# A change to a kernel

A Trainium2 kernel in Tile. Each change is traced through the code before it is run; then its result is given, and at the end why.

## The reference

~~~python
import jax, jax.numpy as jnp
from jax import lax
import numpy as np
D_MODEL = 2048
BATCH = 1
SEQ = 512
DEPTH = 1
DEC_BATCH = 1
DEC_SEQ = 256
PAST_LEN = 128
MIX_WIDTH = D_MODEL
F_WIDTH = MIX_WIDTH // 2
F_GROUPS = 8
F_CH = F_WIDTH // F_GROUPS
A_WIDTH = MIX_WIDTH - F_WIDTH
HEAD_DIM = 64
N_Q_HEADS = A_WIDTH // HEAD_DIM
N_KV_HEADS = 4
GQA_GROUP = N_Q_HEADS // N_KV_HEADS
KV_WIDTH = N_KV_HEADS * HEAD_DIM
IN_WIDTH = F_WIDTH + A_WIDTH + 2 * KV_WIDTH
WINDOW = 128
BLOCK = 128
ROPE_THETA = 10000.0
D_FF = 4 * D_MODEL
EPS = 1e-6
NEG_INF = -1e30
kernel_name = "hymba_fnet_swa_encoder"
def rmsnorm(x, g):
    xf = x.astype(jnp.float32)
    y = xf * lax.rsqrt(jnp.mean(xf * xf, axis=-1, keepdims=True) + EPS)
    return (y * g.astype(jnp.float32)).astype(x.dtype)
def rope_tables(seq_len):
    inv_freq = 1.0 / (ROPE_THETA ** (jnp.arange(0, HEAD_DIM, 2, dtype=jnp.float32) / HEAD_DIM))
    pos = jnp.arange(seq_len, dtype=jnp.float32)
    ang = pos[:, None] * inv_freq[None, :]
    ang = jnp.concatenate([ang, ang], axis=-1)
    return jnp.cos(ang), jnp.sin(ang)
def apply_rope(x, cos, sin):
    half = HEAD_DIM // 2
    x1, x2 = x[..., :half], x[..., half:]
    rot = jnp.concatenate([-x2, x1], axis=-1)
    c = cos[None, :, None, :].astype(x.dtype)
    s = sin[None, :, None, :].astype(x.dtype)
    return x * c + rot * s
def fourier_mix(zf, w_f):
    spec = jnp.fft.fft2(zf.astype(jnp.float32), axes=(1, 3), norm='ortho')
    re = spec.real.astype(zf.dtype)
    return jnp.einsum('bsgc,gcd->bsgd', re, w_f)
def window_attention(q, k, v, sink):
    B, S = q.shape[0], q.shape[1]
    nb = S // BLOCK
    qb = q.reshape(B, nb, BLOCK, N_KV_HEADS, GQA_GROUP, HEAD_DIM)
    pad = ((0, 0), (BLOCK, BLOCK), (0, 0), (0, 0))
    kp = jnp.pad(k, pad).reshape(B, nb + 2, BLOCK, N_KV_HEADS, HEAD_DIM)
    vp = jnp.pad(v, pad).reshape(B, nb + 2, BLOCK, N_KV_HEADS, HEAD_DIM)
    kb = jnp.concatenate([kp[:, :-2], kp[:, 1:-1], kp[:, 2:]], axis=2)
    vb = jnp.concatenate([vp[:, :-2], vp[:, 1:-1], vp[:, 2:]], axis=2)
    scale = HEAD_DIM ** -0.5
    s = jnp.einsum('bnqhgd,bnkhd->bnhgqk', qb, kb).astype(jnp.float32) * scale
    blk = jnp.arange(nb)[:, None] * BLOCK
    qpos = blk + jnp.arange(BLOCK)[None, :]
    kpos = blk - BLOCK + jnp.arange(3 * BLOCK)[None, :]
    valid = (jnp.abs(qpos[:, :, None] - kpos[:, None, :]) <= WINDOW) \
        & (kpos >= 0)[:, None, :] & (kpos < S)[:, None, :]
    s = jnp.where(valid[None, :, None, None, :, :], s, NEG_INF)
    sink_l = sink.astype(jnp.float32).reshape(N_KV_HEADS, GQA_GROUP)[None, None, :, :, None, None]
    m = jnp.maximum(jnp.max(s, axis=-1, keepdims=True), sink_l)
    p = jnp.exp(s - m)
    p = p / (jnp.sum(p, axis=-1, keepdims=True) + jnp.exp(sink_l - m))
    o = jnp.einsum('bnhgqk,bnkhd->bnqhgd', p.astype(v.dtype), vb)
    return o.reshape(B, S, N_Q_HEADS, HEAD_DIM)
def hybrid_layer(x, ln_mix_g, w_in, w_fourier, attn_sink, out_norm_fourier_g,
                 out_norm_attn_g, w_out, ln_mlp_g, w_up, w_down):
    B, S, _ = x.shape
    h = rmsnorm(x, ln_mix_g)
    z = h @ w_in
    o1 = F_WIDTH
    o2 = o1 + A_WIDTH
    o3 = o2 + KV_WIDTH
    zf = z[..., :o1].reshape(B, S, F_GROUPS, F_CH)
    q = z[..., o1:o2].reshape(B, S, N_Q_HEADS, HEAD_DIM)
    k = z[..., o2:o3].reshape(B, S, N_KV_HEADS, HEAD_DIM)
    v = z[..., o3:].reshape(B, S, N_KV_HEADS, HEAD_DIM)
    of = fourier_mix(zf, w_fourier).reshape(B, S, F_WIDTH)
    cos, sin = rope_tables(S)
    q = apply_rope(q, cos, sin)
    k = apply_rope(k, cos, sin)
    oa = window_attention(q, k, v, attn_sink).reshape(B, S, A_WIDTH)
    mixed = jnp.concatenate([rmsnorm(of, out_norm_fourier_g), rmsnorm(oa, out_norm_attn_g)], axis=-1)
    x = x + mixed @ w_out
    h = rmsnorm(x, ln_mlp_g)
    u = jax.nn.relu(h @ w_up)
    x = x + (u * u) @ w_down
    return x
def setup_inputs(seed: int = 0) -> dict:
    key = jax.random.key(seed)
    ks = jax.random.split(key, 16)
    f32 = jnp.float32
    nrm = lambda k, shape, s: jax.random.normal(k, shape, f32) * s
    return {
        'x_prompt': nrm(ks[0], (BATCH, SEQ, D_MODEL), 1.0),
        'x_sample': nrm(ks[1], (DEC_BATCH, DEC_SEQ, D_MODEL), 1.0),
        'ln_mix_g': 1.0 + nrm(ks[2], (DEPTH, D_MODEL), 0.02),
        'w_in': nrm(ks[3], (DEPTH, D_MODEL, IN_WIDTH), D_MODEL ** -0.5),
        'w_fourier': nrm(ks[4], (DEPTH, F_GROUPS, F_CH, F_CH), F_CH ** -0.5),
        'attn_sink': nrm(ks[5], (DEPTH, N_Q_HEADS), 0.5),
        'out_norm_fourier_g': 1.0 + nrm(ks[6], (DEPTH, F_WIDTH), 0.02),
        'out_norm_attn_g': 1.0 + nrm(ks[7], (DEPTH, A_WIDTH), 0.02),
        'w_out': nrm(ks[8], (DEPTH, MIX_WIDTH, D_MODEL), MIX_WIDTH ** -0.5),
        'ln_mlp_g': 1.0 + nrm(ks[9], (DEPTH, D_MODEL), 0.02),
        'w_up': nrm(ks[10], (DEPTH, D_MODEL, D_FF), D_MODEL ** -0.5),
        'w_down': nrm(ks[11], (DEPTH, D_FF, D_MODEL), D_FF ** -0.5),
        'ln_final_g': 1.0 + nrm(ks[12], (D_MODEL,), 0.02),
    }
def trunk(x, ln_mix_g, w_in, w_fourier, attn_sink, out_norm_fourier_g,
          out_norm_attn_g, w_out, ln_mlp_g, w_up, w_down, ln_final_g):
    for l in range(DEPTH):
        x = hybrid_layer(x, ln_mix_g[l], w_in[l], w_fourier[l], attn_sink[l],
                         out_norm_fourier_g[l], out_norm_attn_g[l], w_out[l],
                         ln_mlp_g[l], w_up[l], w_down[l])
    return rmsnorm(x, ln_final_g)
def reference(x_prompt, x_sample, ln_mix_g, w_in, w_fourier, attn_sink,
              out_norm_fourier_g, out_norm_attn_g, w_out, ln_mlp_g, w_up,
              w_down, ln_final_g):
    y_prompt = trunk(x_prompt, ln_mix_g, w_in, w_fourier, attn_sink, out_norm_fourier_g,
                     out_norm_attn_g, w_out, ln_mlp_g, w_up, w_down, ln_final_g)
    y_sample = trunk(x_sample, ln_mix_g, w_in, w_fourier, attn_sink, out_norm_fourier_g,
                     out_norm_attn_g, w_out, ln_mlp_g, w_up, w_down, ln_final_g)
    return (y_prompt, y_sample)
_drawn_inputs = setup_inputs
def setup_inputs(seed=0):
    import zlib
    import numpy as np
    out = dict(_drawn_inputs(seed))
    spreads = {}
    factors = {'attn_sink': 8.0,
     'out_norm_fourier_g': 5.141,
     'out_norm_attn_g': 5.351,
     'ln_mlp_g': 3.671,
     'ln_final_g': 2.914}
    for name, (base, spread) in spreads.items():
        noise = np.random.default_rng([zlib.crc32(name.encode()), seed]).standard_normal(out[name].shape)
        drawn = base * np.exp(spread * noise) if base else spread * noise
        out[name] = __import__('jax').numpy.asarray(drawn.astype(out[name].dtype))
    for name, factor in factors.items():
        out[name] = (out[name] * factor).astype(out[name].dtype)
    return out
~~~

## The kernel

This version passes the check below. Parts that the changes do not touch are left out, as marked.

~~~python
import heapq
import math
from contextlib import ExitStack
import numpy as np
import concourse.bass as bass
import concourse.tile as tile
from concourse import mybir
from concourse._compat import with_exitstack
F32 = mybir.dt.float32
F32R = mybir.dt.float32r
BF16 = mybir.dt.bfloat16
AF = mybir.ActivationFunctionType
ALU = mybir.AluOpType
AX = mybir.AxisListType
PSUM = bass.MemoryType.PSUM
DRAM = bass.MemoryType.DRAM
P = 128
D = 2048
SEQ = 512
DSEQ = 256
T = SEQ + DSEQ
NM = T // P
# ... lines 23 to 27 left out
NKV = 4
# ... lines 29 to 31 left out
HALF = T // 2
NEG = -1e30
@with_exitstack
def hybrid_encoder(ctx: ExitStack, tc: tile.TileContext, a: dict):
# ... lines 36 to 40 left out
    wpool = ctx.enter_context(tc.tile_pool(name="wpool", bufs=1))
# ... lines 42 to 49 left out
    def stat(name, w=NM):
        return cpool.tile([P, w], F32, tag=name, name=name)
    def split(hi, lo, src, scale=None):
        if scale is None:
            nc.scalar.activation(hi, src, AF.Copy)
            nc.vector.tensor_tensor(out=lo, in0=src, in1=f32(hi), op=ALU.subtract)
        else:
            nc.scalar.activation(hi, src, AF.Copy, scale=scale)
            nc.vector.scalar_tensor_tensor(
                out=lo, in0=src, scalar=scale, in1=f32(hi), op0=ALU.mult, op1=ALU.subtract
# ... lines 60 to 64 left out
    def wsplit(raw, g=None):
        hi = wpool.tile(raw.shape, F32R, tag="wh", name="wh", bufs=4)
        lo = wpool.tile(raw.shape, F32R, tag="wl", name="wl", bufs=4)
        if g is None:
            split(hi[:], lo[:], raw[:])
        else:
            for i in range(raw.shape[1]):
                split(hi[:, i, :], lo[:, i, :], raw[:, i, :], g(i))
        return hi, lo
# ... lines 74 to 88 left out
    zf_d = [dpool.tile([P, T], F32, tag=f"zf{i}", name=f"zf{i}") for i in range(FG)]
    zs_d = [dpool.tile([2 * P, T], F32, tag=f"zs{i}", name=f"zs{i}") for i in range(2)]
    kr_d = dpool.tile([4 * P, T], F32, tag="k", name="k")
    qr_d = [[dpool.tile([2 * P, T], F32, tag=f"q{c}{i}", name=f"q{c}{i}") for c in "hl"] for i in range(NKV)]
    of_d = dpool.tile([FG * P, T], F32, tag="of", name="ofd")
    oa_d = [dpool.tile([NH * HD, P], F32, tag=f"oa{i}", name=f"oad{i}") for i in range(NM)]
    y1_d = [[dpool.tile([P, 512], F32, tag=f"y1_{m}_{n}", name=f"y1_{m}_{n}") for n in range(4)] for m in range(NM)]
    x1_d = [[dpool.tile([P, 512], F32, tag=f"x1_{m}_{n}", name=f"x1_{m}_{n}") for n in range(4)] for m in range(NM)]
    w1_d = {x: [[dpool.tile([P, 4, 256], F32, tag=f"{x}{g}{e}", name=f"{x}{g}{e}") for e in range(2)] for g in range(2)] for x in ("s1", "s2")}
    b11_d = [dpool.tile([P, 8, HALF], F32, tag=f"b11{o}", name=f"b11{o}") for o in "hl"]
    s_d = [[dpool.tile([P, 2, HALF], F32, tag=f"s{i}_{j}", name=f"sd{i}_{j}") for j in range(NFF // 4)] for i in range(7)]
# ... lines 100 to 102 left out
    ssx, ssy = stat("ssx", NM * 4), stat("ssy", NM * 4)
# ... lines 104 to 106 left out
    def scale_rows(tmp_pool, ps, g, bufs=None):
# ... lines 108 to 111 left out
    def transpose_scale_split(ps, tmp_pool, src, g, hi, lo, bufs=None):
        transpose4(ps, src)
        split(hi, lo, scale_rows(tmp_pool, ps, g, bufs)[:])
# ... lines 115 to 148 left out
    vhl = vp.tile([P, NM, NKV, 2, HD], F32R, tag="vhl", name="vhl")
    edge(vp)
    kctx = ExitStack()
    with ExitStack() as ph:
        hp = ph.enter_context(tc.tile_pool(name="hp", bufs=1, reuse_waits="tile"))
        pp = ph.enter_context(tc.tile_pool(name="pp1", bufs=4, space=PSUM))
        xr = [[hp.tile([P, 8, HALF], F32, tag=f"xr{k}{t}", name=f"xr{k}{t}") for t in range(2)] for k in range(2)]
        xs = [hp.tile([P, 2, 8, HALF], F32R, tag=f"xs{i}", name=f"xs{i}") for i in range(2)]
        rb = hp.tile([P, T], F32, tag="rb", name="rb")
# ... lines 158 to 163 left out
        def load7(n):
# ... lines 165 to 168 left out
            for i, x in enumerate(terms7.get(s, (s,))[:2]):
# ... lines 170 to 203 left out
        def product7(n):
# ... lines 205 to 208 left out
            if e == 0 and opens:
                for r in range(2):
                    ps7[bank, g, r] = pp.tile([P, 512], F32, **(dict(tag="f", bufs=4) if bank == "Y" and 2 * g + r < 4 else dict(tag="ps", bufs=4)), name="p7")
# ... lines 212 to 242 left out
        def xsum(out, x, y, e):
            nc.vector.tensor_tensor(out=part(out, e), in0=part(x, e), in1=part(y, e), op=ALU.subtract)
        def xhigh(hi, x, e):
            nc.scalar.activation(part(hi, e), part(x, e), AF.Copy)
        def xlow(lo, x, hi, e):
            nc.vector.tensor_tensor(out=part(lo, e), in0=part(x, e), in1=f32(part(hi, e)), op=ALU.subtract)
        (b11, b12), (b21, b22) = [[x[:] for x in row] for row in xr]
# ... lines 250 to 253 left out
        def difference(e):
            fx["d"] = hq["p"].tile([P, 4, HALF], F32, tag="d7", name="d7")[:]
            xsum(fx["d"], b22, b12, e)
# ... lines 257 to 265 left out
        def step(at, n, fn):
            at.setdefault(n, []).append(fn)
        for e in range(2):
            step(high_at, e, lambda e=e: xhigh(h1, b11, e))
            step(low_at, e, lambda e=e: xlow(l1, b11, h1, e))
            step(low_at, 2 + e, lambda e=e: xsum(b11, b22, b11, e))
            step(high_at, 4 + e, lambda e=e: xhigh(h0, b11, e))
            step(low_at, 4 + e, lambda e=e: xlow(l0, b11, h0, e))
# ... lines 274 to 276 left out
            step(low_at, 11 + e, lambda e=e: xsum(b11, b21, b11, e))
            step(high_at, 12 + e, lambda e=e: xhigh(h0, b11, e))
            step(low_at, 13 + e, lambda e=e: xlow(l0, b11, h0, e))
# ... lines 280 to 283 left out
            step(high_at, 18 + e, lambda e=e: xhigh(fx["h12"], b12, e))
            step(low_at, 18 + e, lambda e=e: xlow(fx["l12"], b12, fx["h12"], e))
            step(high_at, 20 + e, lambda e=e: xhigh(h0, b21, e))
            step(low_at, 20 + e, lambda e=e: xlow(l0, b21, h0, e))
        step(low_at, 22, first_block)
        hq = {}
        with tc.tile_pool(name="xp", bufs=2, reuse_waits="tile") as xp:
            wv = [xp.tile([P, 4, 256], F32, tag="raw", name="raw", bufs=4) for _ in range(4)]
            places = xs[1][:].rearrange("p o k t -> p (o k t)").rearrange("p (r o i t) -> p r o i t", r=6, o=2, i=4)
            places = [places[:, i] for i in range(6)]
            places += [xp.tile([P, 2, 4, P], F32R, tag="vt", name="vt", bufs=2)[:] for _ in range(2)]
            xhl = {}
            def load_x(m):
                xt = xp.tile([P, D], F32, tag="xt", name=f"xt{m}", bufs=3)
                if m < 2:
                    for q in range(4):
                        qs = slice(q * 512, (q + 1) * 512)
                        nc.sync.dma_start(xt[:, qs], x_rows(m)[:, qs])
                else:
                    nc.sync.dma_start(xt[:], x_rows(m))
                return xt
            def row_norm(m, xt):
                nc.scalar.activation(xt[:], xt[:], AF.Square, accum_out=ss0[:, m : m + 1])
                rsqrt_of(r0[:, m : m + 1], ss0[:, m : m + 1], D, 1, nc.gpsimd)
            def v_proj(m, between=None):
                pv = pp.tile([P, 512], F32, tag="f", bufs=4, name="pv")
                high = [(0, 0, j) for j in range(4)]
                low = [(1, 0, j) for j in range(4)], [(0, 1, j) for j in range(4)]
                if between is not None:
                    seq = [x for pair in zip(high, low[0]) for x in pair] + low[1]
# ... lines 314 to 321 stand in the diff
                            start=(n == 0 and i == 0), stop=(n == 11 and i == 3),
                        )
                pg = pv[:, :256].rearrange("p (g d) -> p g d", g=NKV)
                return lambda: split(vhl[:, m, :, 0, :], vhl[:, m, :, 1, :], pg, r0[:, m : m + 1])
            def row_scale(m):
                dg = xp.tile([P, P], F32, tag="dg", name="dg", bufs=1)
                nc.gpsimd.tensor_scalar(
                    out=dg[:], in0=ident[:], scalar1=r0[:, m : m + 1], scalar2=1.0, op0=ALU.mult, op1=ALU.mult
                )
                pb = pp.tile([P, 512], F32, tag="f", bufs=4, name="pb")
                nc.tensor.matmul(pb[:, :P], ones[:], dg[:], start=True, stop=True)
                nc.scalar.copy(rb[:, m * P : (m + 1) * P], pb[:, :P])
            def load_wv(j):
                nc.sync.dma_start(wv[j][:], w_in[:, 4 * j : 4 * j + 4, IN_W - 256 :])
            gt = xp.tile([2 * 32, P], F32, tag="gt", name="gt", bufs=1)
            def load_gains(r, *names, queue=nc.sync):
                for x in names:
                    n = a[x].shape[0] // P
                    queue.dma_start(gt[r : r + n, :], a[x].rearrange("(k p) -> k p", p=P))
                    r += n
            def gains(r, n, c0):
                pg = pp.tile([P, 512], F32, tag="f", bufs=4, name="pg")
                nc.tensor.transpose(pg[:, :n], gt[r : r + n, :], ident[r : r + n, r : r + n])
                nc.vector.tensor_scalar(out=gall[:, c0 : c0 + n], in0=pg[:, :n], scalar1=1.0, scalar2=None, op0=ALU.mult)
            with tc.manual_schedule(engines={mybir.EngineType.SP}):
                nc.scalar.dma_start(ident[:], a["c_ident"])
                load_gains(0, "ln_mix_g", queue=nc.scalar)
                xts = [load_x(0)]
                for j in range(4):
# ... lines 351 to 359 stand in the diff
                return pts
            def evacuate(m, pts, js, between=lambda: None):
                t, mm = divmod(m, 3)
                ts = slice(mm * P, (mm + 1) * P)
                made = xhl.setdefault(m, {})
                for j in js:
                    k, e = divmod(j, 2)
                    ks = slice(4 * e, 4 * e + 4)
                    raw = xr[k][t][:, ks, ts]
                    gb = g0[:, 4 * j : 4 * j + 4].rearrange("p (k o) -> p k o", o=1).to_broadcast([P, 4, P])
                    nc.vector.tensor_tensor(out=raw, in0=pts[j][:].rearrange("p (k t) -> p k t", k=4), in1=gb, op=ALU.mult)
                    if (k, t) == (0, 0):
                        made[j] = (xs[0][:, 0, ks, ts], xs[0][:, 1, ks, ts], raw)
                    else:
                        pl = places.pop(0)
                        places.append(pl)
                        made[j] = (pl[:, 0], pl[:, 1], raw)
                between()
                for j in js:
                    hi, lo, raw = made[j]
                    nc.scalar.activation(hi, raw, AF.Copy)
                for j in js:
                    hi, lo, raw = made[j]
                    nc.vector.tensor_tensor(out=lo, in0=raw, in1=f32(hi), op=ALU.subtract)
            def split_wv(j):
                wv[j] = wsplit(wv[j])
            def idle(n):
                pw = pp.tile([P, 512], F32, tag="f", bufs=4, name="pw")
                for i in range(n):
                    nc.tensor.matmul(pw[:, :P], ones[:], ones[:], start=True, stop=True)
            idle(7)
            with tc.manual_schedule(engines={mybir.EngineType.SP, mybir.EngineType.Activation, mybir.EngineType.DVE}):
                pts = four(0)
                idle(6)
                evacuate(0, pts, range(4))
                for j in range(4):
# ... lines 396 to 402 stand in the diff
                    if m == 1:
                        gains(32, 2 * NK, NK)
                    if m > 0:
                        row_scale(m - 1)
                    if m + 1 < NM:
                        evacuate(m + 1, pts, (0, 1))
                        evacuate(m + 1, pts, (2, 3))
                    v_split()
                    if m + 1 < NM:
                        row_norm(m + 1, xts[m + 1])
                    if m + 3 < NM:
                        xts.append(load_x(m + 3))
                    if m == 3:
                        load7(0)
# ... lines 417 to 428 stand in the diff
                row_scale(NM - 1)
        with tc.tile_pool(name="hq", bufs=1, reuse_waits="tile") as hq["p"], tc.manual_schedule(
            engines={mybir.EngineType.SP, mybir.EngineType.Activation, mybir.EngineType.DVE}
        ):
            for n in range(2, 5):
                load7(n)
            high7(2)
            for n in range(NP7):
                for fn in high_at.get(n, ()):
                    fn()
                sum7(n + 3)
                high7(n + 3)
                low7(n + 2)
                for fn in low_at.get(n, ()):
                    fn()
                product7(n)
                out7(n - 1)
                load7(n + 5)
            out7(NP7 - 1)
            out7(-1)
        whole = [[(fx["h11"], fx["l11"]), (fx["h12"], fx["l12"])], [(h0, l0), (h1, l1)]]
        fctx = ExitStack()
        fp = fctx.enter_context(tc.tile_pool(name="fp", bufs=1, reuse_waits="tile"))
        cc = fp.tile([P, 2, P], F32, tag="cc", name="cc")
        ssf = fp.tile([P, T], F32, tag="ssf", name="ssf")
        fst = {}
        def load_group(g):
            wf = fp.tile([P, P], F32, tag="wf", name="wf", bufs=2)
            nc.sync.dma_start(wf[:], a["w_fourier"][g])
            z = fp.tile([P, T], F32, tag="zf", name="zf", bufs=2)
# ... lines 459 to 468 left out
        def fold(g):
            z, wf = fst.pop(g)
            nc.vector.tensor_tensor(out=z[:], in0=z[:], in1=rb[:], op=ALU.mult)
            pc = pp.tile([P, 512], F32, tag="f", bufs=4, name="pc")
# ... lines 473 to 500 left out
        def stage1(g, b):
            sh, sl, cw, ah, al = fst[g]
            pa = pp.tile([P, 512], F32, tag="f", bufs=4, name="pa")
# ... lines 504 to 528 left out
        def stage2(g):
            ah, al = fst.pop(g)[3:]
            pe = pp.tile([P, 512], F32, tag="f", bufs=4, name="pe")
            pz = pp.tile([P, 512], F32, tag="f", bufs=4, name="pz2")
# ... lines 533 to 536 left out
            of = fp.tile([P, T], F32, tag="of", name="of")
# ... lines 538 to 540 left out
            nc.vector.tensor_scalar(out=of[:, 512:768], in0=pz[:, 0:256], scalar1=math.sqrt(2.0), scalar2=None, op0=ALU.mult)
            if g == 0:
                nc.gpsimd.tensor_tensor(out=ssf[:], in0=of[:], in1=of[:], op=ALU.mult)
            else:
                sq = fp.tile([P, T], F32, tag="zf", name="sq", bufs=2)
                nc.gpsimd.tensor_tensor(out=sq[:], in0=of[:], in1=of[:], op=ALU.mult)
                nc.gpsimd.tensor_tensor(out=ssf[:], in0=ssf[:], in1=sq[:], op=ALU.add)
            nc.scalar.activation(of[:], of[:], AF.Copy, scale=gcat[:, g : g + 1])
            nc.scalar.dma_start(of_d[g * P : (g + 1) * P, :], of[:])
        def fourier_norm():
            ps_r = pp.tile([P, 512], F32, tag="f", bufs=4, name="ps_r")
            for m in range(NM):
                nc.tensor.matmul(ps_r[:, m : m + 1], ssf[:, m * P : (m + 1) * P], ones[:, 0:1], start=True, stop=True)
            rsqrt_of(r1[:], ps_r[:, :NM], FG * P, NM)
            fctx.close()
            zo["p"] = ph.enter_context(tc.tile_pool(name="zo", bufs=1, reuse_waits="tile"))
        zo = {}
        kt = {}
        def open_attention():
            kp = kt["kp"] = kctx.enter_context(tc.tile_pool(name="kp", bufs=1, side="right", reuse_waits="tile"))
            for name, shape, src in (
                ("mask", [P, 384], a["c_mask"]), ("cosr", [P, T], a["c_cos"]), ("sinr", [P, T], a["c_sin"]),
                ("sink", [P, 64], a["attn_sink"].partition_broadcast(P)),
            ):
                kt[name] = kp.tile(shape, F32, tag=name, name=name)
                nc.sync.dma_start(kt[name][:, : src.shape[1]], src)
            for t in (kt["cosr"][:], kt["sinr"][:]):
                nc.vector.tensor_tensor(out=t, in0=t, in1=rb[:], op=ALU.mult)
            kt["kd"] = kp.tile([P, NKV, T], F32R, tag="kd", name="kd")
# ... lines 570 to 576 stand in the diff
        ys = {}
        def cross(pair, s):
            ts = slice(s * 256, (s + 1) * 256)
            y = ys[pair, s] = kt["kp"].tile([P, 2, 256], F32, tag="zy", name="zy", bufs=2)
            for b in range(2):
                nc.gpsimd.tensor_tensor(out=y[:, b], in0=zt[pair][:, 1 - b, ts], in1=kt["sinr"][:, ts], op=ALU.mult)
        def turned(pair, s):
            ts = slice(s * 256, (s + 1) * 256)
            z, y = zt[pair][:, :, ts], ys.pop((pair, s))
            cb = kt["cosr"][:, ts].rearrange("p (o t) -> p o t", o=1).to_broadcast([P, 2, 256])
            nc.vector.tensor_tensor(out=z, in0=z, in1=cb, op=ALU.mult)
            for b, op in enumerate((ALU.subtract, ALU.add)):
                nc.vector.tensor_tensor(out=z[:, b], in0=z[:, b], in1=y[:, b], op=op)
        def parts(pair, s, when=lambda dt, fn: fn()):
            ts = slice(s * 256, (s + 1) * 256)
            z = zt[pair][:, :, ts]
            out, scale = ([kr_d[o * 2 * P : (o + 1) * 2 * P] for o in range(2)], None) if pair == 0 else (qr_d[order[pair]], HD ** -0.5)
# ... lines 594 to 600 stand in the diff
                low = lambda: nc.vector.tensor_tensor(out=z.bitcast(F32R), in0=z, in1=f32(hi[:]), op=ALU.subtract)
            else:
                nc.scalar.activation(hi[:], z, AF.Copy, scale=scale)
                low = lambda: nc.vector.scalar_tensor_tensor(
                    out=z.bitcast(F32R), in0=z, scalar=scale, in1=f32(hi[:]), op0=ALU.mult, op1=ALU.subtract
                )
            put(0, f32(hi[:]))
            when(t_zl, low)
            when(t_zp, lambda: put(1, z))
        def load_k():
            nc.sync.dma_start(f32(kt["kd"][:]), kr_d[:].rearrange("(p h) t -> p h t", h=NKV))
        units = [(b, g) for b in range(NM) for g in range(NKV)]
        state = {}
# ... lines 614 to 620 stand in the diff
                    nc.sync.dma_start(f32(qs[i * HD : (i + 1) * HD, o]), qr_d[g][o][:, t0].rearrange("(d h) t -> d h t", h=4))
        todo = {}
        def after(piece, fn):
            todo.setdefault(piece, []).append(fn)
        for g in range(FG):
            p0 = (0.5, 1.5, 2.5, 3.5, 4.5, 5.5, 6.5, 7.5)[g]
            if g > 0:
                after(p0 - 1, lambda g=g: load_group(g))
            after(p0, lambda g=g: fold(g))
            for b in range(3):
                after(p0 + 1 + (b == 2) * 0.5, lambda g=g, b=b: stage1(g, b))
            after(p0 + 2, lambda g=g: stage2(g))
        after(10, fourier_norm)
# ... lines 634 to 647 stand in the diff
        in_raw, in_w = {}, {}
        def piece_load(p):
            if p < n_in:
                j, c0 = p % 4, cols[p // 4]
                in_raw[p] = wload(w_in[:, 4 * j : 4 * j + 4, c0 : c0 + 256], 4, 256)
            elif p < n_in + 2:
                out_load(p - n_in)
        def piece_split(p):
            if p < n_in:
                raw = in_raw.pop(p)
                wh, wl = in_w[p] = [wpool.tile([P, 4, 256], F32R, tag=f"w{c}", name=f"w{c}", bufs=4) for c in "hl"]
                hi, lo = (w[:].rearrange("p i (d h) -> p i h d", h=4) for w in (wh, wl))
                split(hi, lo, raw[:].rearrange("p i (h d) -> p i h d", h=4))
                piece_load(p + 2)
            else:
                out_split(p - n_in, p - n_in < 2)
        with tc.manual_schedule(engines={mybir.EngineType.SP}):
            piece_load(0)
            piece_load(1)
        piece_split(0)
        piece_split(1)
        last = ExitStack()
        for piece in range(n_in):
            pair, j = divmod(piece, 4)
            if piece == 19:
                last.enter_context(tc.manual_schedule(engines={mybir.EngineType.SP, mybir.EngineType.Activation, mybir.EngineType.DVE, mybir.EngineType.Pool}))
            if j == 0:
                ps = [[pp.tile([P, 512], F32, tag="ps", bufs=4, name="pz") for _ in range(2)] for _ in range(2)]
            piece_split(piece + 2)
            wh, wl = in_w.pop(piece)
            for c in range(2):
                cs = slice(c * P, (c + 1) * P)
# ... lines 680 to 687 left out
                if j == 3:
                    if c == 0 and pair >= 2:
                        z_tile(pair)
                    if pair < 2:
                        zs = fp.tile([P, T], F32, tag="zs", name="zs", bufs=2)
                        put = [zs[:, :HALF], zs[:, HALF:]]
                    else:
                        put = [zt[pair][:, c, s * HALF : (s + 1) * HALF] for s in range(2)]
                    for s in range(2):
                        (nc.vector.tensor_copy if piece == n_in - 1 and c == 1 else nc.scalar.copy)(put[s], ps[c][s][:, :HALF])
                    if pair < 2:
                        nc.scalar.dma_start(zs_d[pair][c * P : (c + 1) * P, :], zs[:])
# ... lines 700 to 711 left out
    pp3 = att.enter_context(tc.tile_pool(name="pp3", bufs=1, space=PSUM, reuse_waits="tile"))
    mask, sink, kd = (kt[c] for c in ("mask", "sink", "kd"))
    def key_blocks(b):
        lo, hi = (0, 3) if b < 4 else (4, 5)
        return max(lo, b - 1), min(hi, b + 1)
    def qk(u, heads):
        b, g = units[u]
# ... lines 719 to 721 left out
        for h in heads:
            s = tiles.pop("s", None) or pp3.tile([P, 512], F32, tag="s", name="s", bufs=3)
            st[f"s{h}"] = s
            for o in range(2):
                nc.tensor.matmul(s[:, :nk], st["qs"][:, 1 - o, h, :], kd[:, g, k0 * P : k0 * P + nk], start=(o == 0), stop=(o == 1))
    def row_max(u, heads):
        b, g = units[u]
# ... lines 729 to 743 left out
        hs = slice(heads[0], heads[-1] + 1)
# ... lines 745 to 747 left out
    def exps(u, heads):
        b, g = units[u]
# ... lines 750 to 759 left out
    def normalize(u):
        k0, k1 = key_blocks(units[u][0])
# ... lines 762 to 770 left out
        st["pt"] = {}
    def trans(u, kb):
        st = state[u]
        k0, k1 = key_blocks(units[u][0])
        if k0 + kb > k1:
            return
        pt = tiles.pop("t", None) or pp3.tile([P, 512], F32, tag="t", name="t", bufs=3)
        for h in range(4):
            nc.tensor.transpose(pt[:, h * P : (h + 1) * P], st["p"][:, h, kb * P : (kb + 1) * P], ident[:])
        th = ap_.tile([P, 512], F32R, tag="th", name="th", bufs=4)
        tl = ap_.tile([P, 512], F32R, tag="tl", name="tl", bufs=4)
        later(t_th, lambda: nc.scalar.activation(th[:], pt[:], AF.Copy))
        later(t_tl, lambda: nc.vector.tensor_tensor(out=tl[:], in0=pt[:], in1=f32(th[:]), op=ALU.subtract))
        st["pt"][kb] = (th, tl)
    def pv(u, kb):
        b, g = units[u]
# ... lines 787 to 793 left out
        th, tl = st["pt"].pop(kb)
# ... lines 795 to 820 left out
    def load_oa(m, when=lambda dt, fn: fn(), spare=None):
        oa_tiles(m)
        oh, ol, sr = oa[m]
        if spare is None:
            raws = [op.tile([P, 4, P], F32, tag="oar", name="oar", bufs=2)[:] for _ in range(2)]
# ... lines 826 to 833 left out
                nc.scalar.activation(raw, raw, AF.Square)
            nc.vector.tensor_tensor(out=raws[1], in0=raws[1], in1=raws[0], op=ALU.add)
        def reduce():
            nc.vector.tensor_reduce(out=sr[:], in_=raws[1].rearrange("p k t -> p t k"), op=ALU.add, axis=AX.X)
        when(t_oa0, lambda: parts_of(0))
        when(t_oa1, lambda: parts_of(1))
        when(max(t_sq, t_oa0, t_oa1), squares)
        when(max(t_red, t_sq, t_oa0, t_oa1), reduce)
    pace, t_first, t_qk, d_qk, t_max, t_exp, t_norm = 7.37, 4, -4.5, 1.73, 0.4, 2.65, 3.65
    t_trans, d_trans, t_th, t_tl, t_pv, d_pv, t_ob, t_os, t_put = 9.2, 1.05, 1.2, 1.4, 16.2, 0, 0.5, -0.6, 2.2
    t_w, t_of, t_xc, t_y, t_oa, t_oa0, t_oa1, t_lq = 42.05, 7.45, -0.05, 2.7, 67, 4.2, 4.95, 1.5
    t_low = {2: 3.3}
    t_cross, t_turn, t_parts = (0, 0.1, 52), (3, 6, 56), (8.7, 9.8, 58.2)
    t_sq, t_red, t_w3, d_w, t_of1, t_of2, t_lof, t_la = 6.7, 7.9, 1.65, 2.15, 3, 6.5, 15.2, 1
    events, clock = [], [0.0, 0]
    def at(t, fn):
        clock[1] += 1
        heapq.heappush(events, (t, clock[1], fn))
    def later(dt, fn):
        at(clock[0] + dt, fn)
    def run_events(t):
        while events and events[0][0] <= t:
            clock[0], _, fn = heapq.heappop(events)
            fn()
    for u in range(len(units)):
        t = pace * u + t_first
        for h in range(4):
            dt = t_qk + d_qk * h
            at(t + dt, lambda u=u, h=h: qk(u, (h,)))
# ... lines 863 to 870 stand in the diff
    for s in range(3):
        at(t_cross[s], lambda s=s: cross(len(cols) - 1, s))
        at(t_turn[s], lambda s=s: turned(len(cols) - 1, s))
        at(t_parts[s], lambda s=s: parts(len(cols) - 1, s, later))
    at(t_oa, lambda: load_oa(0, later))
    for m in range(1, NM - 1):
        at(8 * (18 + m) - t_la, lambda m=m: load_oa(m, later))
    def split_of(m):
        for i, raw in enumerate(of_raw[m]):
            w = raw.shape[1]
            hi, lo = (ofs[m][o][:, w * i : w * i + w, :] for o in range(2))
            nc.scalar.activation(hi, raw[:], AF.Copy)
            low = lambda hi=hi, lo=lo, raw=raw: nc.vector.tensor_tensor(out=lo, in0=raw[:], in1=f32(hi), op=ALU.subtract)
            if m in t_low:
                later(t_low[m], low)
            else:
                low()
        if m == 3:
            load_of(5)
    def proj_slot(outs, pieces, step=lambda k: None, late=0):
        for k in range(8):
            wh, wl = pieces[k // 2]
            for ps, lh, ll in outs:
                for n, (l, w) in enumerate(((lh, wh), (lh, wl), (ll, wh))):
                    if n == 2 and k < late:
                        continue
                    nc.tensor.matmul(ps, l(k), w[:, k % 2, :], start=(k == 0 and n == 0), stop=(k == 7 and n == 2))
                for kk in range(late if k == late - 1 else 0):
                    nc.tensor.matmul(ps, ll(kk), pieces[kk // 2][0][:, kk % 2, :], start=False, stop=False)
            step(k)
    load_of(1)
    ofs = [[op.tile([P, FG, P], F32R, tag=f"of{c}{m}", name=f"of{c}{m}") for c in "hl"] for m in range(NM)]
    at(-2, lambda: split_of(0))
    at(t_w3, lambda: out_split(3, False))
    for i, t in ((4, 20), (5, 22), (6, 28), (7, 36)):
        at(t, lambda i=i: out_load(i))
    for m in range(2, 5):
        at(8 * m - t_lof, lambda m=m: load_of(m))
    for m in range(1, NM):
        at(8 * m - {1: t_of1, 2: t_of2}.get(m, t_of), lambda m=m: split_of(m))
    for n in range(4):
        for j in range(4):
            at(48 * n + t_w + d_w * j, lambda i=4 * n + 4 + j: out_split(i))
    if True:
        tiles = {"s": pp3.tile([P, 512], F32, tag="s", name="s", bufs=3), "mm": pp3.tile([P, 512], F32, tag="mm", name="pm", bufs=2), "t": pp3.tile([P, 512], F32, tag="t", name="t", bufs=3)}
        run_events(-0.5)
        for n in range(4):
            for m in range(NM):
                ps = tiles.pop("mm", None) or pp3.tile([P, 512], F32, tag="mm", name="pm", bufs=2)
                slot = n * NM + m
# ... lines 921 to 940 left out
    def x1_transpose(pt, n, mp, yp):
        for s in range(2):
            transpose4(pt[:, s, :], yp[:, s, :])
    def x1_factors(pt, n, mp, when=lambda dt, fn: fn()):
        cx = bp.tile([P, 8, 2, P], F32, tag="cx", name="cx", bufs=2)
        gb = gm[:, 4 * n : 4 * n + 4].rearrange("p (i r o) -> p r i o", i=2, o=1).to_broadcast([P, 2, 2, P])
        for s in range(2):
            nc.vector.tensor_tensor(
                out=cx[:, 2 * s : 2 * s + 2], in0=pt[:, s, :].rearrange("p (i r t) -> p r i t", i=2, r=2), in1=gb, op=ALU.mult
            )
        k0, ts = 2 * (n % 2), slice(mp * P, (mp + 1) * P)
# ... lines 952 to 958 left out
        for i, (f, c, w) in enumerate(((0, 0, 2), (2, 3, 5))):
            hi, lo = (xf[:, f : f + w, o, k0 : k0 + 2, ts] for o in range(2))
            when(u_hi * i, lambda hi=hi, c=c, w=w: nc.scalar.activation(hi, cx[:, c : c + w], AF.Copy))
            when(
                u_hi * i + u_lo, lambda hi=hi, lo=lo, c=c, w=w: nc.vector.tensor_tensor(
                    out=lo, in0=cx[:, c : c + w], in1=f32(hi), op=ALU.subtract
                )
            )
    NG = DFF // 512
# ... lines 968 to 970 left out
    p_d = [[dpool.tile([P, 2, HALF], F32, tag=f"p{q}_{g}", name=f"pd{q}_{g}") for g in range(NG)] for q in range(4)]
    units = [(0, g) for g in range(NG)] + [(1, g) for g in (NG - 1, *range(NG - 1))]
    uw, uo, ux, ups = {}, {}, {}, {}
    C11, C12, C22, C21 = range(4)
    def up_load(u, name):
        if u >= len(units):
            return
        kh, g = units[u]
        c, par = int(name[1]) - 1, int(name[2]) - 1
        pool, tag, bufs = (wpool, "raw", 2) if c == 0 else (up, "ur", 4)
# ... lines 981 to 1009 left out
    def up_product(u, s):
        kh, g = units[u]
        _, f, bank = steps[s]
        if s == first_of[bank]:
            ups[u, bank] = pp.tile([P, 2, 512], F32, tag="ps", name="pu")
        ps = ups[u, bank]
# ... lines 1016 to 1025 left out
    right = [[xf[:, f] for _, f, _ in steps], []]
    def up_tile(u, q, load=False):
        o = uo[u, q] = up.tile([P, 2, HALF], F32, tag="o", name="o", bufs=8)
        if load:
            nc.gpsimd.dma_start(o[:], p_d[q][units[u][1]][:])
# ... lines 1031 to 1038 left out
    def up_put(u, q):
        nc.scalar.dma_start(p_d[q][units[u][1]][:], uo.pop((u, q))[:])
    def up_relu2(u, q, dst):
# ... lines 1042 to 1044 left out
        if dst:
            nc.scalar.dma_start(dst[units[u][1]][:], o)
    def up_left(u, i, x, y, op):
        sm = uo[u, {6: C22, 4: C11}[i]] if u == len(units) - 1 and i in (4, 6) else up.tile([P, 2, HALF], F32, tag="sm", name="sm", bufs=3)
        nc.vector.tensor_tensor(out=sm[:], in0=uo[u, x][:], in1=uo[u, y][:], op=op)
        (nc.gpsimd if u == len(units) - 1 else nc.scalar).dma_start(s_d[i][units[u][1]][:], sm[:])
    def up_out(u, s):
        if units[u][0] == 0:
# ... lines 1053 to 1059 left out
        if s in (1, 4, 5, 6):
            up_relu2(u, q, {C11: s_d[2], C22: s_d[3], C12: a21_d}.get(q))
    def up_after(u, s):
        if u < 0 or units[u][0] == 0:
# ... lines 1064 to 1073 left out
    def up_step(u, s):
        q = 7 * u + s
        at = lambda d: divmod(q + d, 7)
        more = lambda d: q + d < 7 * len(units)
        if more(2):
            up_low(*at(2))
        up_product(u, s)
        if more(3):
            up_sum(*at(3))
            up_high(*at(3))
        if q > 0:
            up_out(*at(-1))
# ... lines 1086 to 1089 left out
        for x in {0: ("a21", "a22"), 1: ("a11",), 3: ("a12",)}.get(s, ()):
            up_load(u + 1, x)
        v = u if s == 0 else u + 1
        if NG < v < len(units) and s in (0, 4, 5, 6):
            up_tile(v, {4: C11, 5: C12, 6: C22, 0: C21}[s], True)
        i, o = divmod(q - 7 * (NG - 3) - 2, 2)
        if i in (0, 1):
            if (i, o) == (0, 0):
                right.append(up_ctx.enter_context(tc.tile_pool(name="xs", bufs=2, side="right", reuse_waits="tile")))
# ... lines 1099 to 1112 left out
    def x2_sums(i):
        ta, tb = (up.tile([P, 2, HALF], F32, tag="o", name="xt", bufs=8) for _ in range(2))
# ... lines 1115 to 1121 left out
    def x2_split(i):
        fs, src = xq[i].pop(0)
        hi, lo = (up.tile([P, 2, HALF], F32R, tag="sm", name="xhl", bufs=3) for _ in range(2))
        split(hi[:, : len(fs)], lo[:, : len(fs)], src)
        for j, f in enumerate(fs):
            for o, x in enumerate((hi, lo)):
# ... lines 1128 to 1136 left out
    with tc.tile_pool(name="pp4", bufs=1, space=PSUM, reuse_waits="tile") as pq, tc.manual_schedule(
        engines={mybir.EngineType.Activation, mybir.EngineType.DVE, mybir.EngineType.Pool, mybir.EngineType.SP}
    ):
        yps = {}
        def turn_loads(half):
# ... lines 1142 to 1159 left out
            at(max(8 * half + u_xr, clock[0]), add)
# ... lines 1161 to 1166 left out
        def x1_rows(n, mp, yp, outs):
            t = 24 * n + 8 * mp + 8
            rows = list(zip((mp, mp + 3), outs))
# ... lines 1170 to 1178 left out
            def factors():
                pt = pq.tile([P, 2, 512], F32, tag="pt", name="ptx", bufs=1)
                x1_transpose(pt, n, mp, yp)
                later(u_cx, lambda: x1_factors(pt, n, mp, later))
            at(t + u_sum, sums)
            at(t + u_sum + u_sq, squares)
            if (n, mp) == (3, 2):
                pending.append((n, mp, yp))
            else:
                at(t + u_tr, factors)
# ... lines 1189 to 1194 left out
        for half in range(2, 12):
            at(8 * (half - 1) + u_ld, lambda half=half: turn_loads(half))
        for n in range(3):
            for j in range(4):
                at(24 * n + u_w + u_dw * j, lambda i=4 * n + 20 + j: out_split(i))
        for x in ("a11", "a12"):
            at(75, lambda x=x: up_load(0, x))
        for s in range(2):
            at(90.2 + 2.2 * s, lambda s=s: (up_high(0, s), up_low(0, s)))
        for n in range(4):
            pieces = out_w[1, n]
            for mp in range(3):
# ... lines 1207 to 1209 left out
                if n == 0:
                    at(8 * half + u_r, lambda mp=mp: row_factors(mp))
# ... lines 1212 to 1216 left out
    pp = ctx.enter_context(tc.tile_pool(name="pp5", bufs=4, space=PSUM, reuse_waits="tile"))
    manual = ctx.enter_context(tc.manual_schedule(engines={mybir.EngineType.Activation, mybir.EngineType.DVE}))
    pts = [(pp.tile([P, 2, 512], F32, tag="ps", name="ptx"), n, mp) for n, mp, _ in pending]
    up_product(0, 0)
    up_product(0, 1)
    for (pt, n, mp), (_, _, yp) in zip(pts, pending):
        x1_transpose(pt, n, mp, yp)
    out_ctx.close()
    up_ctx = ExitStack()
    up = up_ctx.enter_context(tc.tile_pool(name="up", bufs=1, reuse_waits="tile"))
# ... lines 1227 to 1284 left out
    def last_rows(u, ps):
        r = NM - 1
# ... lines 1287 to 1294 left out
        pq = pp.tile([P, 2, 512], F32, tag="ps", name="pdq")
# ... lines 1296 to 1312 left out
        for c in range(2):
            x, cs = (x0, x1)[c], slice(512 - 512 * c, 1024 - 512 * c)
# ... lines 1315 to 1349 left out
    def loads(u):
        kh, i, j = dunits[u]
        g = kh * HP // 2 + j
        srcs = [x[g] for x in left_terms.get(i, (s_d[i],))]
        ss = [factor_tile(u, what) for what, _ in zip(("sr", "s2"), srcs)]
# ... lines 1355 to 1357 left out
    def sums(u):
# ... lines 1359 to 1363 left out
        for t, o in ws:
            if o is not None:
# ... lines 1366 to 1379 left out
    def products(u, ps, m, cols=(0, 512), out=None, j0=0, j1=NFF // 8 - 1):
        _, i, j = dunits[u]
        (sh, sl, _), whl = parts[u]
        for c0 in cols:
            o = ps[m][:, c0 : c0 + 512] if out is None else out
            ts, ns = slice(m * P, (m + 1) * P), slice(c0, c0 + o.shape[1])
            for q, t in ((0, 0), (0, 1), (1, 0), (1, 1), (0, 2), (1, 2)) if u == 1 and m == 0 else ((0, 0), (0, 1), (0, 2), (1, 0), (1, 1), (1, 2)):
                wh, wl, _ = whl[q]
# ... lines 1388 to 1400 left out
    UL = len(units) - 1
    for u in range(len(units)):
        for s in range(2 if u == 0 else 0, 7):
            up_step(u, s)
            x2_jobs.get((u, s), lambda: None)()
            if u == 0 and s == 3:
                for x in pts:
# ... lines 1408 to 1415 left out
    ps = [pp.tile([P, 2, 512], F32, tag="ps", name="pd") for _ in range(3)]
    ps = [x[:].rearrange("p a b -> p (a b)") for x in ps]
# ... lines 1418 to 1430 left out
    acc = [[None, None] for m in range(NM)]
    for i in range(2 * NM):
        if i == 2 * NM - 1:
# ... lines 1434 to 1442 left out
    for u, (kh, i, j) in enumerate(dunits):
        if j == 0 and u > 0:
            ps = [pp.tile([P, 2, 512], F32, tag="ps", name="pd") for _ in range(3)]
# ... lines 1446 to 1450 left out
        if 1 <= u <= NM:
            for n in range(4):
                nc.gpsimd.dma_start(acc4(u - 1, n), x1_d[u - 1][n][:])
        if u == NM + 1:
# ... lines 1455 to 1459 left out
        def evacuate(m, ns=None, i=i, ps=ps):
            for r, c, sign in results[i]:
                x, y = acc[3 * r + m][c][:], ps[m]
                if ns is not None:
# ... lines 1464 to 1474 left out
        if final and j == HP // 2 - 2:
            take(ps[2][:, 512:], NM - 1, 1536)
# ... lines 1477 to 1496 left out
        if behind is not None:
# ... lines 1498 to 1555 left out
~~~

## The check

Each version is built for the chip and then run in the instruction-level simulator with its race detector on. The run must end, and the outputs must be finite and agree with the reference within bounds. A version can fail by a data race, a semaphore race, a deadlock, NaN or inf, wrong values, a read of memory that it has not written, or a refusal by the build. The simulator fills memory that was never written with NaN and refuses most reads of bytes that still belong to an earlier tile. Tile gives a tile its slot at its first write; tiles of one tag take their slots in the order in which the code first writes them, while other ready work may be reordered; a deadlock over slots is found when the kernel is built.

## Change 1, to the kernel above

~~~diff
--- before.py
+++ after.py
@@ -314,8 +314,8 @@
                 else:
                     seq = [x for three in zip(high, low[1], low[0]) for x in three]
                 for n, (l, r, j) in enumerate(seq):
-                    if n == 10 and between is not None:
-                        between()
+                    if between is not None and n in between:
+                        between[n]()
                     for i in range(4):
                         nc.tensor.matmul(
                             pv[:, :256], xhl[m][j][l][:, i], wv[j][r][:, i, :],
@@ -351,9 +351,9 @@
                     load_wv(j)
                 xts.append(load_x(1))
                 load_gains(32, "ln_mlp_g", "out_norm_fourier_g", "out_norm_attn_g")
-            def four(m):
-                pts = [pp.tile([P, 512], F32, tag="ps", bufs=4, name="pt") for _ in range(4)]
-                for j in range(4):
+            def four(m, js=range(4), pts=()):
+                pts = list(pts) + [pp.tile([P, 512], F32, tag="ps", bufs=4, name="pt") for _ in js]
+                for j in js:
                     transpose4(pts[j], xts[m][:, j * 512 : (j + 1) * 512])
                     if m == 0 and j == 0:
                         gains(0, NK, 0)
@@ -396,7 +396,10 @@
                     split_wv(j)
                 row_norm(0, xts[0])
                 xts.append(load_x(2))
-                v_split = v_proj(0, lambda: pts.__setitem__(slice(None), four(1)))
+                v_split = v_proj(0, {
+                    8: lambda: pts.__setitem__(slice(None), four(1, (0, 1))),
+                    10: lambda: pts.__setitem__(slice(None), four(1, (2, 3), pts)),
+                })
                 for m in range(NM):
                     if m > 0 and m + 1 < NM:
                         pts = four(m + 1)
@@ -417,12 +420,10 @@
                         load7(1)
                         for o in range(2):
                             nc.scalar.dma_start(b11_d[o][:], f32(xs[0][:, o]))
-                    if m == NM - 1:
-                        xsum(b11, b12, b11, 0)
-                        xsum(b11, b12, b11, 1)
                     if m > 0:
                         v_split = v_proj(m)
                 for n in range(2):
+                    xsum(b11, b12, b11, n)
                     high7(n)
                     low7(n)
                 v_split()
@@ -570,7 +571,7 @@
         zt = {}
         t_zl, t_zp = 1.1, 1.9
         def z_tile(pair):
-            zt[pair] = zo["p"].tile([P, 2, T], F32, tag="zs", name="zs") if pair in (2, 3) else kt["kp"].tile([P, 2, T], F32, tag="zs", name="zs", bufs=2)
+            zt[pair] = zo["p"].tile([P, 2, T], F32, tag="zs", name="zs") if pair in (2, 3) else kt["kp"].tile([P, 2, T], F32, tag="zs", name="zs")
         def load_z(pair):
             z_tile(pair)
             nc.sync.dma_start(zt[pair][:], zs_d[pair][:].rearrange("(b p) t -> p b t", p=P))
@@ -594,7 +595,7 @@
             if pair == len(cols) - 1:
                 hi = kt["kp"].tile([P, 2, 256], F32R, tag="zy", name="zh", bufs=2)
             else:
-                hi = kt["kp"].tile([P, 2, 4, P], F32R, tag="qs", name="zh", bufs=2)[:, 0].rearrange("p (b h) t -> p b (h t)", b=2)
+                hi = kt["kp"].tile([P, 2, 4, P], F32R, tag="qs", name="zh", bufs=3)[:, 0].rearrange("p (b h) t -> p b (h t)", b=2)
             put = lambda o, x: nc.scalar.dma_start(out[o][:, ts].rearrange("(b p) t -> p b t", p=P), x)
             if scale is None:
                 nc.scalar.activation(hi[:], z, AF.Copy)
@@ -614,7 +615,7 @@
         def load_q(u):
             b, g = units[u]
             t0 = slice(b * P, (b + 1) * P)
-            qs = kt["kp"].tile([P, 2, 4, P], F32R, tag="qs", name="qs", bufs=2)
+            qs = kt["kp"].tile([P, 2, 4, P], F32R, tag="qs", name="qs", bufs=3)
             state[u] = {"qs": qs}
             for i in range(2):
                 for o in range(2):
@@ -634,14 +635,14 @@
         after(10, open_attention)
         cols = [2048, 1536, 1024, 1280, 1792]
         order = [None, 2, 0, 1, 3]
-        for pair, t, ahead in ((0, 10.5, 10), (2, 11.5, None), (1, 13.5, 11), (3, 15, None)):
+        for pair, t, ahead in ((0, 10.5, 10), (2, 11.5, None), (3, 15, None), (1, 16.5, 12)):
             if ahead is not None:
                 after(ahead, lambda pair=pair: load_z(pair))
             for s in range(3):
                 after(t + s // 2 * 0.5, lambda pair=pair, s=s: cross(pair, s))
                 after(t + 0.5 + s // 2 * 0.5, lambda pair=pair, s=s: (turned(pair, s), parts(pair, s)))
         after(15, load_k)
-        for u in range(2):
+        for u in range(3):
             after(17.5 + 0.5 * u, lambda u=u: load_q(u))
         after(18, lambda: load_of(0, [kt["kp"].tile([P, 4, P], F32, tag="zy", name="ofr", bufs=2) for _ in range(2)]))
         n_in = 4 * len(cols)
@@ -863,8 +864,8 @@
             at(t + dt + t_max, lambda u=u, h=h: row_max(u, (h,)))
             at(t + dt + t_exp, lambda u=u, h=h: exps(u, (h,)))
         at(t + t_norm, lambda u=u: normalize(u))
-        if u + 2 < len(units):
-            at(t + t_lq + 2 * (u == 1), lambda u=u: load_q(u + 2))
+        if u + 3 < len(units):
+            at(t + t_lq + {0: 9.4, 1: 3}.get(u, 0), lambda u=u: load_q(u + 3))
         for kb in range(3):
             at(t + t_trans + d_trans * kb, lambda u=u, kb=kb: trans(u, kb))
             at(t + t_pv + d_pv * kb, lambda u=u, kb=kb: pv(u, kb))
~~~

### Trace

1. The hunks in order.
   - `v_proj`: `between` becomes a map from `n` to a function.
   - `four`: gains `js` and `pts`, and still uses tag "ps", 4 banks.
   - The call for m=0: block 1's transposes are split over n=8 and n=10.
   - `xsum(b11, b12, b11, e)`: moves from before `v_proj(5)` into the `for n in range(2)` loop after it.
   - Tag "zs" in `kp`: `bufs=2` drops to the pool default, 1.
   - Tag "qs" in `kp` (names "zh" and "qs"): 2 becomes 3.
   - Pair order: pair 1 goes last, at 16.5, with its load at 12.
   - `load_q` is called for three units up front; later loads are for `u + 3` at changed times.

2. The `between` map. For m=0, `seq` is four (high, low[0]) pairs, then four of low[1], so n runs 0 to 11 and both keys 8 and 10 are met. At n=8, `four(1, (0, 1))` makes two tiles, transposes `xts[1]` columns 0–1023 into `pts[0]` and `pts[1]`, and writes the two into the outer `pts` list. At n=10, `four(1, (2, 3), pts)` builds `list(pts)` plus two, so indices 2 and 3 exist, and they take columns 1024–2047. The result has four entries when `evacuate(1, pts, (0, 1))` and `(2, 3)` run. `pts` is next rebound at `pts = four(m + 1)` for m ≥ 1, after `v_proj(0)` has returned. `four(0)` and `four(m + 1)` take the defaults, and a `range` can be walked twice. The list is right.

3. Do the transposes, now two positions earlier for half of them, damage pv's open group or wait on something later? pv is a tile of tag "f"; the transposes go to "ps" tiles. The Trainium skill, on PSUM, says `first_mm` clears bits only in its own 2 KiB bank, and each of these tiles is [P, 512] fp32, one bank. The four "ps" slots held `four(0)`'s tiles, whose readers are the multiplies in `evacuate(0, pts, range(4))`, earlier in the code on DVE and independent of `v_proj(0)`. `xts[1]` was loaded before, and its in-place Square is in `row_norm(1, ...)`, later. No cycle and no premature read.

4. The moved `xsum`. It computes b12 − b11 into b11. b12 is `xr[0][1]`, filled by `evacuate` for blocks 3, 4 and 5; the last call is `evacuate(5)` inside m=4. b11's original value is read by the hi/lo splits of blocks 0 to 2, all earlier, and `b11_d` is stored from `xs[0]`, not from the raw tile. The first later printed reader is `xhigh(h1, b11, e)` at n=0 and 1 of the product loop, after both halves e=0 and e=1 are done. Does anything between need the old or new b11? Between stand, among others, `high7(0)`, `low7(0)`, `high7(1)`, `low7(1)`, whose bodies are left out; the called indices are those of the `load7(0)` and `load7(1)` weight loads. Previously the sum stood before all four, so a reader of the new b11 half 1 in `high7(0)` would be the only hazard, and no printed line shows one. The sum itself adds no wait beyond evacuations already issued.

5. One "zs" slot in `kp`. Users of that pool and tag are pairs 0, 1 and 4; pairs 2 and 3 go to `zo["p"]`.
   - Pair 0: loaded at 10, cross at 10.5, 10.5, 11, turned and parts at 11, 11, 11.5.
   - Pair 1: loaded at 12, cross at 16.5, 16.5, 17, parts at 17, 17, 17.5.
   - Pair 4: `z_tile` at piece 19, j=3, c=0; used by the events at 0 to about 60.

   Is any old tile touched after the next one's first write? 11.5 < 12 and 17.5 < 19, so no. `parts` for pairs 0 and 1 uses the immediate `when`, so the in-place low and its `put(1, z)` are also issued at those points; Tile's release waits for those DMAs. With the old order (pair 1 at 13.5, load at 11) one slot would have overlapped; the new `ahead` of 12 removes that. `zs_d[1]` is written at piece 7, ahead of 12.

6. The one slot of `zo` "zs": pair 2 is written at piece 11 and finishes at 12.5; pair 3 is written at piece 15 and finishes at 16. Neither timing changed.

7. Tag "zy", 2 slots. Pair 3 crosses at 15, 15, 15.5 and its last `turned` is at 16. Pair 1: y for s=0 and 1 at 16.5; at 17 the list runs turned 0, turned 1, then cross 2 by registration order, so a slot is free; turned 2 at 17.5. `load_of(0, [...])` takes both slots at 18. Pair 1 just fits before it.

8. Tag "qs", 3 slots. Twelve "zh" tiles (pairs 0, 2, 3, 1) come first; pair 4's `hi` is "zy". At 17.5 the list holds pair 1's last `parts` before `load_q(0)`, since pairs register first. Then `load_q(1)` at 18 and `load_q(2)` at 18.5. The dispatch of `todo` is left out, but half keys such as 17.5 were already used, and 18.5 lies below piece 19.
   Unit 2 is (0, 2) and reads `qr_d[2]`; `order[1]` is 2, so pair 1 writes it, s=0 at 17 covering columns 0–255, and columns 0–127 are read. Written first. Units 0 and 1 read `qr_d[0]` and `qr_d[1]`, from pairs 2 and 3, done by 16.

9. Later loads, t = 7.37u + 4.
   - u=0: `load_q(3)` at 4 + 1.5 + 9.4 = 14.9. It reuses qs0, whose last `qk(0, (3,))` is at 4 − 4.5 + 5.19 = 4.69. It reads `qr_d[3]`, from pair 4, whose first `parts` event is at 8.7 with the second put at 10.6. Written first.
   - u=1: `load_q(4)` at 15.87; `qk(1)` ends at 12.06.
   - u=2: `load_q(5)` at 20.24; `qk(2)` ends at 19.43.
   - u=10: 79.2 against 78.39.
   - u=20: `load_q(23)` at 152.9; u=21 is refused by `u + 3 < len(units)`.

   First uses: `qk(3)` starts at 21.61 and `qk(4)` at 28.98, after their loads. The order 3, 4, 5 is kept. For g=3, columns 256–511 are put by 9.8 + 1.9 and columns from 512 by 60.1; the first such read is unit 19, at 16·7.37 + 5.5 = 123.4. All reads follow their writes.

10. Deadlock over SP? Each DMA waits only on `qk` matmuls or ACT puts earlier in the code, so in-order issue has no cycle. Space in `kp`: minus 6144 bytes (2·768·4), plus 4096 (2·4·128·4): it shrinks by 2048. "zh" and "qs" both now state 3. New operands: none; `xsum` is the same DVE instruction.

11. Weighing. The riskiest new access is the reuse of the single `kp` "zs" slot by pair 1 and then pair 4; it is closed by the `(1, 16.5, 12)` entry, with the last use at 17.5 before piece 19. Next is `load_q(3)` reading `qr_d[3]`, closed by the 9.4 delay. What remains open lies in left-out bodies (`high7`, `low7`, the `todo` dispatch). The forecast is a pass.

Verdict before the run: it passes the check (chance of passing: 88 in 100).

### Result

The version passed the check. It also gave the right result on a Trainium2 chip.

## Why change 1 passed

A near version produced NaN or inf:

~~~text
NonfiniteError: qh3_87 has 32768 nan elements, 100%
~~~

From that version to this one:

~~~diff
--- before.py
+++ after.py
@@ -866,5 +866,5 @@
         at(t + t_norm, lambda u=u: normalize(u))
         if u + 3 < len(units):
-            at(t + t_lq + 2 * (u == 1), lambda u=u: load_q(u + 3))
+            at(t + t_lq + {0: 9.4, 1: 3}.get(u, 0), lambda u=u: load_q(u + 3))
         for kb in range(3):
             at(t + t_trans + d_trans * kb, lambda u=u, kb=kb: trans(u, kb))
~~~

The easiest place to break is the prefetch that now runs three units ahead. `load_q(3)` reads `qr_d[3]`, which `order[4]` = 3 gives to pair 4, the last pair. Its `parts` run from the event heap: `t_parts` starts at 8.7, so the high half is put at 8.7 and the low half at 8.7 + 1.9 = 10.6.

In the near version `at(t + t_lq + 2 * (u == 1), ...)` places `load_q(3)` at 4 + 1.5 = 5.5, before either put is traced. Tile orders a read only after writes already in the code, so the load takes DRAM nobody has written, which the simulator holds as NaN. The message fits: `qh3` is the tag of `qr_d[3][0]`, and `qr_d[g][o][:, t0]` has 256 × 128 = 32768 elements, all NaN.

The entry `0: 9.4` moves the load to 14.9, after both puts and still ahead of `qk(3, (0,))` at 21.61. The entry `1: 3` puts `load_q(4)` at 15.87; the old 14.87 would have preceded unit 3's load.

The deciding rule, write before read in traced order, comes from the code and the simulator's stated handling of unwritten memory; the tensor's name comes from the message.

The trace in hindsight. Step 9 decided it: it set `load_q(3)` at 14.9 against puts at 8.7 and 10.6, the exact relation the near version broke. Its other times recount correctly.

Step 10 is false in "waits only on `qk` matmuls or ACT puts": `load_z(1)` on SP also waits for the Pool reads in `cross` and the DVE writes in `turned` and `parts`, since it reuses pair 0's "zs" slot. All of these stand earlier in the code, so its conclusion holds.

Step 4 rested on the left-out `high7` and `low7`, step 8 on the left-out `todo` dispatch; the pass settles both for the simulator, and the chip gave the right result in its run. Step 4 is too narrow in naming `high7(0)` as "the only hazard": `low7(0)` also now stands before the sum of half 1.

To carry over. When a prefetch distance grows in a kernel whose code order comes from timed events, compute each early load's event time against the event that writes its DRAM source, above all for the source produced last.
